# A change to a kernel

A Trainium2 kernel in raw Bass. Each change is traced through the code before it is run; then its result is given, and at the end why.

## The inputs

From the reference program:

~~~python
D_MODEL = 2048
BATCH = 1
SEQ = 256
DEPTH = 1
DEC_BATCH = 8
DEC_SEQ = 8
PAST_LEN = 256
PAGE_SIZE = 128
HEAD_DIM = 128
NSA_HEADS = 8
NSA_KV_HEADS = 2
NSA_GROUP = NSA_HEADS // NSA_KV_HEADS
CMP_LEN = 32
CMP_STRIDE = 16
SEL_BLOCK = 64
SEL_TOP_N = 16
WINDOW = 512
FORCE_BONUS = 1.0e4
MOBA_HEADS = 4
MOBA_BLOCK = 256
MOBA_TOP_K = 3
MEM_HEADS = 4
N_MEM = 256
NSA_Q_BLOCK = 64
MOBA_Q_BLOCK = 32
NSA_WIDTH = NSA_HEADS * HEAD_DIM
NSA_KV_WIDTH = NSA_KV_HEADS * HEAD_DIM
MOBA_WIDTH = MOBA_HEADS * HEAD_DIM
MEM_WIDTH = MEM_HEADS * HEAD_DIM
N_BRANCH = 3
IN_SPLITS = (NSA_WIDTH, 2 * NSA_KV_WIDTH, 2 * NSA_KV_WIDTH, 2 * NSA_KV_WIDTH, 3 * NSA_HEADS, NSA_WIDTH,
             MOBA_WIDTH, 2 * MOBA_WIDTH, MOBA_WIDTH, MEM_WIDTH, MEM_WIDTH, N_BRANCH * D_MODEL)
IN_WIDTH = sum(IN_SPLITS)
RMS_EPS = 1e-6
NEG_INF = -1e30
kernel_name = 'hybrid_nsa_moba_memory_step'
_drawn_inputs = setup_inputs
def setup_inputs(seed: int = 0) -> dict:
    key = jax.random.key(seed)
    ks = jax.random.split(key, 24)
    f32 = jnp.float32
    n_pages = PAST_LEN // PAGE_SIZE
    n_pool = (5 * DEC_BATCH * n_pages + 3) // 4
    win_rows = min(WINDOW, PAST_LEN)
    def nrm(k, shape, scale):
        return jax.random.normal(k, shape, f32) * scale
    page_table = jax.random.permutation(ks[0], n_pool)[:DEC_BATCH * n_pages].reshape(DEC_BATCH, n_pages).astype(jnp.int32)
    return {
        'x_prompt': nrm(ks[1], (BATCH, SEQ, D_MODEL), 1.0),
        'x_sample': nrm(ks[2], (DEC_BATCH, DEC_SEQ, D_MODEL), 1.0),
        'cache_cmp_kv': nrm(ks[3], (DEPTH, n_pool, PAGE_SIZE, 2, NSA_KV_HEADS, HEAD_DIM), 1.0),
        'cache_sel_kv': nrm(ks[4], (DEPTH, n_pool, PAGE_SIZE, 2, NSA_KV_HEADS, HEAD_DIM), 1.0),
        'cache_moba_kv': nrm(ks[5], (DEPTH, n_pool, PAGE_SIZE, 2, MOBA_HEADS, HEAD_DIM), 1.0),
        'cache_win_kv': nrm(ks[6], (DEPTH, DEC_BATCH, win_rows, 2, NSA_KV_HEADS, HEAD_DIM), 1.0),
        'cache_mem_kv': nrm(ks[7], (DEPTH, DEC_BATCH, N_MEM, 2, MEM_HEADS, HEAD_DIM), 1.0),
        'page_table': page_table,
        'mem_prompt': nrm(ks[8], (BATCH, N_MEM, D_MODEL), 1.0),
        'norm_g': 1.0 + nrm(ks[9], (DEPTH, D_MODEL), 0.1),
        'w_in': nrm(ks[10], (DEPTH, D_MODEL, IN_WIDTH), D_MODEL ** -0.5),
        'phi_pos': nrm(ks[11], (DEPTH, 2, CMP_LEN, HEAD_DIM), 0.1),
        'phi_w1': nrm(ks[12], (DEPTH, 2, CMP_LEN, HEAD_DIM, HEAD_DIM), (CMP_LEN * HEAD_DIM) ** -0.5),
        'phi_w2': nrm(ks[13], (DEPTH, 2, HEAD_DIM, HEAD_DIM), HEAD_DIM ** -0.5),
        'mem_norm_g': 1.0 + nrm(ks[14], (DEPTH, D_MODEL), 0.1),
        'w_mem_kv': nrm(ks[15], (DEPTH, D_MODEL, 2 * MEM_WIDTH), D_MODEL ** -0.5),
        'w_br_nsa': nrm(ks[16], (DEPTH, NSA_WIDTH, D_MODEL), NSA_WIDTH ** -0.5),
        'w_br_moba': nrm(ks[17], (DEPTH, MOBA_WIDTH, D_MODEL), MOBA_WIDTH ** -0.5),
        'w_br_mem': nrm(ks[18], (DEPTH, MEM_WIDTH, D_MODEL), MEM_WIDTH ** -0.5),
        'w_out': nrm(ks[19], (DEPTH, D_MODEL, D_MODEL), D_MODEL ** -0.5),
        'final_norm_g': 1.0 + nrm(ks[20], (D_MODEL,), 0.1),
    }
def setup_inputs(seed=0):
    import zlib
    import numpy as np
    out = dict(_drawn_inputs(seed))
    spreads = {}
    factors = {'phi_pos': 5.805}
    for name, (base, spread) in spreads.items():
        noise = np.random.default_rng([zlib.crc32(name.encode()), seed]).standard_normal(out[name].shape)
        drawn = base * np.exp(spread * noise) if base else spread * noise
        out[name] = jnp.asarray(drawn.astype(out[name].dtype))
    for name, factor in factors.items():
        out[name] = (out[name] * factor).astype(out[name].dtype)
    return out
~~~

## The kernel

This version passes the check below. Parts that the changes do not touch are left out, as marked.

~~~python
import numpy as np
import concourse.bass as bass
from concourse import mybir
from contextlib import ExitStack
P = 128
D_MODEL, SEQ, DEC_BATCH, DEC_SEQ, PAST, PAGE = 2048, 256, 8, 8, 256, 128
HD, NSA_H, GROUPS, MOBA_H, MEM_H, N_MEM = 128, 8, 2, 4, 4, 256
REP = NSA_H // GROUPS
CMP_LEN, CMP_STRIDE = 32, 16
N_CMP = SEQ // CMP_STRIDE - 1
EPS = 1e-6
NEG = -1e30
# ... lines 13 to 15 left out
HEADS = NSA_H + MOBA_H + MEM_H
# ... lines 17 to 22 left out
NG = 3 * NSA_H
# ... lines 24 to 54 left out
def build(nc, A):
    ctx = ExitStack()
    with ctx:
# ... lines 58 to 82 left out
        vis_cmp = fixed("vis_cmp", [P, 2, NSA_H])
# ... lines 84 to 199 left out
        (s_ready, vc_rdy, max_rdy, exp_done, p_ready, pt_ready, pt_copied, o_ready, o_copied, z_rdy, z_tanh, z_done, g0_rdy,
         smp_saved, pt_win_copied) = [sem(n) for n in ("s_ready vc_rdy max_rdy exp_done p_ready pt_ready pt_copied o_ready "
# ... lines 202 to 228 left out
        def _(sp):
# ... lines 230 to 296 left out
            for i in range(NSA_H):
                weight_tile(1, J_Z + i + 1)
                if i == NSA_H - 1:
                    sp.wait_ge(o_ready, NSA_H)
# ... lines 301 to 304 left out
                if i == NSA_H - 2:
                    sp.wait_ge(s_ready, 3 * NSA_H)
# ... lines 307 to 309 left out
                if i == NSA_H - 1:
# ... lines 311 to 328 left out
        def _(pool):
# ... lines 330 to 343 left out
            for k in range(3):
                for h in range(NSA_H):
# ... lines 346 to 375 left out
            pool.wait_ge(s_ready, 3 * NSA_H)
            for b in range(DEC_BATCH):
# ... lines 378 to 382 left out
                nc.gpsimd.tensor_copy(qb_pad[:, :, 0:DEC_SEQ], q_smp[:, b, NSA_H:HEADS, :]).then_inc(b_staged, 1)
                if b == 0:
                    pool.wait_ge(o_ready, NSA_H)
# ... lines 386 to 405 left out
        def _(act):
# ... lines 407 to 564 left out
            for i in range(NSA_H):
# ... lines 566 to 568 left out
                act.wait_ge(o_ready, i + 1)
                nc.scalar.activation(o_t[:, i, 0:SEQ], OB[:, 0:SEQ], ACT.Copy)
                nc.scalar.activation(o_t[:, i + NSA_H, 0:SEQ], OB[:, SEQ:2 * SEQ], ACT.Copy).then_inc(o_copied, 1)
                if i + 1 < NSA_H:
# ... lines 573 to 580 left out
            for b in range(DEC_BATCH):
# ... lines 582 to 586 left out
                nc.scalar.activation(o_t[:, NSA_H:HEADS, SEQ + b * DEC_SEQ:SEQ + (b + 1) * DEC_SEQ],
# ... lines 588 to 632 left out
        def _(dve):
# ... lines 634 to 760 left out
                    split_lo(u, k + (J_MEM + 3))
            for k in range(2):
                for u in range(2):
                    dve.wait_ge(mm_done[u], J_CMP + k + 2)
                    ch.link(nc.vector.tensor_tensor(kv_t[:, 2 * k + u, :], W[u][:, 0:TOK], inv[:], ALU.mult))
                    dve.sem_inc(w_free[u], 1)
                    rows = kv_t[:, 2 * k + u, 0:SEQ].rearrange("p (g n s) -> p g s n", g=PAGES, s=CMP_STRIDE)
                    nc.vector.tensor_copy(cmp_t[:, k, 2 * DEC_BATCH + u, :].rearrange("p (g s n) -> p g s n", g=PAGES, s=CMP_STRIDE),
                                          rows).then_inc(own_cmp, 1)
                    split_lo(u, J_CMP + k + 1)
            ch.settle()
            def query_tile(u, j, slot):
                dve.wait_ge(mm_done[u], j + 2)
                nc.vector.scalar_tensor_tensor(slot, W[u][:, 0:TOK], SCALE, inv[:], ALU.mult, ALU.mult).then_inc(w_free[u], 1)
                split_lo(u, j + 1)
            def cmp_low(c, q0, q1, count, half=None):
                src, high, dst = raw_blocks(c, q0, q1, half), high_blocks(q0, q1, half), low_blocks(c, q0, q1, half)
                dve.wait_ge(c_hi_rdy, count)
                nc.vector.tensor_tensor(dst, src, high.bitcast(f32), ALU.subtract).then_inc(c_lo_rdy, 1)
            with dve.Fori(0, J_PHI - J_Q - 2) as k:
                for u in range(2):
                    query_tile(u, k + J_Q, one(q_t, k * 2 + u))
            cmp_low(0, 0, 2 * FIRST_SEQS, 1)
            for u in range(2):
                query_tile(u, J_PHI - 2, q_t[:, 8 + u, :])
            cmp_low(0, 2 * FIRST_SEQS, 2 * SEQS + 1, 2)
            for u in range(2):
                query_tile(u, J_PHI - 1, q_t[:, 10 + u, :])
            def hidden_in(c):
                first, second = ((S0, P0), (S1, P1))[c]
                rows = hx[:, c, 0:270].rearrange("p (q n) -> p q n", n=N_CMP)
                ch.link(nc.vector.tensor_copy(st[:, c:c + 1], first[:, 288:289]))
                ch.link(nc.vector.tensor_scalar_add(rows, first[:, 0:288].rearrange("p (q n) -> p q n", n=CMP_STRIDE)[:, :, 0:N_CMP], st[:, c:c + 1]))
                ch.link(nc.vector.tensor_copy(st[:, c:c + 1], second[:, 289:290]))
                nc.vector.scalar_tensor_tensor(rows, second[:, 0:288].rearrange("p (q n) -> p q n", n=CMP_STRIDE)[:, :, 1:CMP_STRIDE],
                                               st[:, c:c + 1], rows, ALU.add, ALU.add).then_inc(hid_x, 1)
            def hidden_out(c):
                dve.wait_ge(hid_e, c + 1)
                ch.link(nc.vector.tensor_scalar(he[:, c, 0:270], he[:, c, 0:270], 0.5, 0.5, ALU.mult, ALU.add))
                nc.vector.tensor_tensor(hid[:, c, :], hx[:, c, 0:270], he[:, c, 0:270], ALU.mult).then_inc(hid_rdy, 1)
            for k in range(4):
                query_tile(0, J_PHI + k, q_t[:, 12 + k, :])
                if k == 1:
                    cmp_low(1, 0, 2 * SEQS + 1, 3, 0)
                dve.wait_ge(mm_done[1], J_PHI + k + 2)
                dve.sem_inc(w_free[1], 1)
                if k % 2 == 1:
                    hidden_in(k // 2)
                if k < 3:
                    split_lo(1, J_PHI + k + 1)
                if k == 1:
                    cmp_low(1, 0, 2 * SEQS + 1, 4, 1)
                if k % 2 == 1:
                    hidden_out(k // 2)
            for n in range(4):
                dve.wait_ge(v_hi_rdy, n + 1)
                nc.vector.tensor_tensor(w_lo[:, 1, 4 * n:4 * n + 4], raw[:, 1, 4 * n:4 * n + 4], w_hi[:, 1, 4 * n:4 * n + 4].bitcast(f32),
                                        ALU.subtract).then_inc(v_lo_rdy, 1)
            dve.wait_ge(v_lo_rdy, 4)
            dve.sem_inc(lo_ready[1], 1)
            dve.wait_ge(kc_done, 1)
            nc.vector.tensor_copy(kc[:].rearrange("p s n -> p (s n)"), S2[:, 0:270]).then_inc(kc_rdy, 1)
            dve.wait_ge(kv_out, 32)
            dve.wait_ge(smp_saved, 2)
            for g in range(GROUPS):
                own = S2[:, (2 * DEC_BATCH + g) * N_CMP:(2 * DEC_BATCH + g + 1) * N_CMP]
                nc.vector.tensor_copy(kv_t[:, 3 + g, TOK - N_CMP:TOK], own)
                nc.vector.tensor_copy(kv_t[:, 4 + g, SEQ:SEQ + N_CMP], own).then_inc(kc_rdy, 1)
            def prompt_softmax(i):
                slope = slopes[:, i:i + 1]
                slope_x = slopes[:, i + NSA_H:i + NSA_H + 1]
                dve.wait_ge(s_ready, i * 3 + 1)
                nc.vector.tensor_tensor(p_c[:, 0, 0:N_CMP], S0[:, 0:N_CMP], mask_cmp[:, 0, 0:N_CMP], ALU.add)
                ch.link(nc.vector.tensor_tensor(p_c[:, 1, 0:N_CMP], S0[:, 384 + N_CMP:384 + 2 * N_CMP], mask_cmp[:, 1, 0:N_CMP], ALU.add))
                nc.vector.reduce_max(nmx[:, 0:2], p_c[:, :, 0:N_CMP], AX, negate=True).then_inc(max_rdy, 1)
                ch.link(nc.vector.scalar_tensor_tensor(p_sel[:], dist[:, 128:512], slope, S0[:, N_CMP:384 + N_CMP], ALU.mult, ALU.add))
                nc.vector.reduce_max(nmx[:, 2:3], p_sel[:, 0:128], AX, negate=True)
                nc.vector.reduce_max(nmx[:, 3:4], p_sel[:, 128:384], AX, negate=True).then_inc(max_rdy, 1)
                dve.wait_ge(s_ready, i * 3 + 2)
                ch.link(nc.vector.scalar_tensor_tensor(p_win[:], dist[:, 128:512], slope, S1[:, 0:384], ALU.mult, ALU.add))
                nc.vector.reduce_max(nmx[:, 4:5], p_win[:, 0:128], AX, negate=True)
                nc.vector.reduce_max(nmx[:, 5:6], p_win[:, 128:384], AX, negate=True).then_inc(max_rdy, 1)
                if i % REP == 0:
                    nc.vector.tensor_copy(vc_g[0:N_CMP, :], S1[0:N_CMP, 384:512]).then_inc(vc_rdy, 1)
                dve.wait_ge(s_ready, i * 3 + 3)
                if i < MOBA_H:
                    ch.link(nc.vector.scalar_tensor_tensor(p_x[:].rearrange("p q n -> p (q n)")[:, 0:384],
                                                           dist[:, 128:512], slope_x, S2[:, 0:384], ALU.mult, ALU.add))
                    nc.vector.reduce_max(nmx[:, 6:7], cross_rows(i, 0), AX, negate=True)
                    nc.vector.reduce_max(nmx[:, 7:8], cross_rows(i, 1), AX, negate=True).then_inc(max_rdy, 1)
                else:
                    ch.link(nc.vector.scalar_tensor_tensor(p_x[:].rearrange("p q n -> p (q n)"),
                                                           dist[:], slope_x, S2[:],
                                                           ALU.mult, ALU.add))
                    nc.vector.reduce_max(nmx[:, 6:8], p_x[:], AX, negate=True).then_inc(max_rdy, 1)
                dve.wait_ge(exp_done, i * 8 + 6)
                ch.link(nc.vector.reciprocal(rsc[:, 0:6], sums[:, 0:6]))
                def scale_p(p, n, q, br):
                    return nc.vector.tensor_scalar(p, p, rsc[:, n:n + 1], gate_rows[:, q, i * 3 + br:i * 3 + br + 1],
                                                   ALU.mult, ALU.mult)
                scale_p(p_c[:, 0, 0:N_CMP], 0, 0, 0)
                scale_p(p_c[:, 1, 0:N_CMP], 1, 1, 0)
                scale_p(p_sel[:, 0:128], 2, 0, 1)
                scale_p(p_sel[:, 128:384], 3, 1, 1).then_inc(p_ready, 1)
                scale_p(p_win[:, 0:128], 4, 0, 2)
                scale_p(p_win[:, 128:384], 5, 1, 2).then_inc(p_ready, 1)
                dve.wait_ge(exp_done, i * 8 + 8)
                ch.link(nc.vector.reciprocal(rsc[:, 6:8], sums[:, 6:8]))
                nc.vector.tensor_scalar_mul(cross_rows(i, 0), cross_rows(i, 0), rsc[:, 6:7])
                nc.vector.tensor_scalar_mul(cross_rows(i, 1), cross_rows(i, 1), rsc[:, 7:8]).then_inc(p_ready, 1)
            def sample_softmax(b):
                dve.wait_ge(bs_ready, b * 3 + 1)
                nc.vector.reduce_max(nmx[0:64, 1:2], S0[0:64, 272:272 + N_CMP], AX, negate=True)
                ch.link(nc.vector.tensor_tensor_reduce(out=pb_nsa[:, 0:KEYS_S], in0=S0[:, 0:KEYS_S], in1=bias_nsa[:], scale=1.0,
                                                       scalar=NEG, op0=ALU.add, op1=ALU.max, accum_out=st[:, 2:3]))
                nc.vector.tensor_scalar_mul(nmx[:, 0:1], st[:, 2:3], -1.0).then_inc(bmax_rdy, 1)
                dve.wait_ge(bs_ready, b * 3 + 2)
                ch.link(nc.vector.tensor_tensor_reduce(out=pb_moba[:, 0:KEYS_S], in0=S1[:, 0:KEYS_S], in1=bias_moba[:], scale=1.0,
                                                       scalar=NEG, op0=ALU.add, op1=ALU.max, accum_out=st[:, 3:4]))
                nc.vector.tensor_scalar_mul(nmx[:, 2:3], st[:, 3:4], -1.0).then_inc(bmax_rdy, 1)
                dve.wait_ge(bs_ready, b * 3 + 3)
                if b == 0:
                    dve.wait_ge(new_zero, 1)
                nc.vector.tensor_copy(vs_new[32:32 + N_CMP, 0:2 * P], S2[32:32 + N_CMP, 256:512]).then_inc(bvc_rdy, 1)
                nc.vector.reduce_max(nmx[:, 3:4], S2[:, 0:N_MEM], AX, negate=True).then_inc(bmax_rdy, 1)
                dve.wait_ge(bexp_done, b * 4 + 2)
                nc.vector.reciprocal(rsc[:, 0:1], sums[:, 0:1])
                ch.link(nc.vector.reciprocal(rsc[0:64, 1:2], sums[0:64, 1:2]))
                nc.vector.tensor_scalar(pb_nsa[:, 0:KEYS_S], pb_nsa[:, 0:KEYS_S], rsc[:, 0:1], gate_smp[:, b:b + 1], ALU.mult, ALU.mult)
                nc.vector.tensor_scalar(pb_nsa[0:64, 288:288 + N_CMP], pb_nsa[0:64, 288:288 + N_CMP], rsc[0:64, 1:2], gate_smpc[:, b:b + 1],
                                        ALU.mult, ALU.mult).then_inc(bp_ready, 1)
                dve.wait_ge(bexp_done, b * 4 + 4)
                nc.vector.reciprocal(rsc[:, 2:3], sums[:, 2:3])
                ch.link(nc.vector.reciprocal(rsc[:, 3:4], sums[:, 3:4]))
                nc.vector.tensor_scalar_mul(pb_moba[:, 0:KEYS_S], pb_moba[:, 0:KEYS_S], rsc[:, 2:3]).then_inc(bp_ready, 1)
                nc.vector.tensor_scalar_mul(pb_mem[:], pb_mem[:], rsc[:, 3:4]).then_inc(bp_ready, 1)
            with dve.Fori(0, 3) as k:
                for u in range(2):
                    value_tile(u, k + J_V, k + 2, TOK, inv)
            dve.wait_ge(kv_out, 32)
            dve.wait_ge(hid_rdy, 2)
            nc.vector.memset(vc_g[:], 0.0).then_inc(pc_zero, 1)
            nc.vector.memset(p_c[:], 0.0).then_inc(pc_zero, 1)
            dve.wait_ge(pc_zero, 2)
            prompt_softmax(0)
            for u in range(2):
                value_tile(u, J_V + 3, 5, TOK, inv)
            for u in range(2):
                dve.wait_ge(v_out[u], 16 * 7)
            def z_scaled(u, i):
                dve.wait_ge(mm_done[u], i + (J_Z + 2))
                ch.link(nc.vector.tensor_tensor(z_t[:, i * 2 + u, :], W[u][:, 0:TOK], inv[:], ALU.mult))
                dve.sem_inc(w_free[u], 1)
                dve.sem_inc(z_rdy, 1)
                split_lo(u, i + (J_Z + 1))
            def z_gated(u, i):
                slot = z_t[:, i * 2 + u, :]
                dve.wait_ge(z_tanh, i * 2 + (u + 1))
                nc.vector.scalar_tensor_tensor(slot, z_tmp[:], 1.0, slot, ALU.add, ALU.mult).then_inc(z_done, 1)
            for i in range(NSA_H):
                dve.wait_ge(pt_ready, i * 3 + 1)
                nc.vector.tensor_copy(pt_ab[:, 0, :], P0[:]).then_inc(pt_copied, 1)
                dve.wait_ge(pt_ready, i * 3 + 3)
                cols = 384 if i < MOBA_H else 512
                nc.vector.tensor_copy(pt_x[:].rearrange("p n q -> p (n q)")[:, 0:cols], S2[:, 0:cols]).then_inc(pt_copied, 1)
                z_scaled(0, i)
                if i + 1 < NSA_H:
# ... lines 928 to 942 left out
            for b in range(DEC_BATCH):
# ... lines 944 to 957 left out
                nc.vector.tensor_tensor(o_t[:, 0:NSA_H, SEQ + b * DEC_SEQ:SEQ + (b + 1) * DEC_SEQ],
# ... lines 959 to 973 left out
            dve.wait_ge(o_copied, NSA_H)
# ... lines 975 to 1080 left out
        def _(pe):
# ... lines 1082 to 1208 left out
            def prompt_scores(i):
                g = i // REP
                flat = kv_t[:].rearrange("p a c -> p (a c)")
                k0 = (g + 4) * TOK
                c0 = N_CMP + P
                nc.tensor.matmul(S0[:, 0:c0], q_t[:, i, 0:P], flat[:, k0 - N_CMP:k0 + P], start=True, stop=True)
                nc.tensor.matmul(S0[:, c0:c0 + SEQ + N_CMP], q_t[:, i, P:SEQ], flat[:, k0:k0 + SEQ + N_CMP],
                                 start=True, stop=True).then_inc(s_ready, 1)
                nc.tensor.matmul(S1[:, 0:128], q_t[:, i, 0:P], kv_t[:, g + 6, 0:P], start=True, stop=True)
                mm = nc.tensor.matmul(S1[:, 128:384], q_t[:, i, P:SEQ], kv_t[:, g + 6, 0:SEQ], start=True, stop=True)
                if i % REP == 0:
                    mm = nc.tensor.matmul(S1[0:N_CMP, 384:512], hid[:, 1, (2 * DEC_BATCH + g) * N_CMP:(2 * DEC_BATCH + g + 1) * N_CMP],
                                          w_phi2[:, 1, :], start=True, stop=True)
                mm.then_inc(s_ready, 1)
                c1 = P if i < MOBA_H else SEQ
                if i >= MOBA_H:
                    nc.tensor.matmul(S2[:, 0:P], q_t[:, i + NSA_H, 0:P], kv_t[:, i + 8, P:SEQ], start=True, stop=True)
                nc.tensor.matmul(S2[:, c1 - P:c1], q_t[:, i + NSA_H, 0:P], kv_t[:, i + 8, 0:P], start=True, stop=True)
                nc.tensor.matmul(S2[:, c1:c1 + SEQ], q_t[:, i + NSA_H, P:SEQ], kv_t[:, i + 8, 0:SEQ],
                                 start=True, stop=True).then_inc(s_ready, 1)
# ... lines 1229 to 1248 left out
            def prompt_values(i):
                g = i // REP
                pe.wait_ge(pt_copied, i * 2 + 2)
# ... lines 1252 to 1267 left out
                else:
                    for kb in range(2):
                        mm = nc.tensor.matmul(OB[:, SEQ:2 * SEQ], v_rows[:, kb, (i + 4) * P:(i + 5) * P], pt_x[:, kb, :],
                                              start=(kb == 0), stop=(kb == 1))
                mm.then_inc(o_ready, 1)
            def sample_scores(b):
                pe.wait_ge(b_staged, b * 3 + 3)
                pe.wait_ge(kt_in, b * 96 + 96)
                for g in range(GROUPS):
                    nc.tensor.matmul(S0[32 * g:32 * g + 32, 272:272 + N_CMP], q_smp[:, b, REP * g:REP * g + REP, :].rearrange("p h t -> p (h t)"),
                                     kc[:, b * 2 + g, :], start=True, stop=True)
                for n in range(4):
                    g = n % 2
                    mm = nc.tensor.matmul(S0[32 * n:32 * n + 32, 0:KEYS_S], q_smp[:, b, REP * g:REP * g + REP, :].rearrange("p h t -> p (h t)"), kt_nsa[:, n, :],
                                          start=True, stop=True)
                mm.then_inc(bs_ready, 1)
                for h in range(MOBA_H):
                    mm = nc.tensor.matmul(S1[32 * h:32 * h + 32, 0:KEYS_S], qb_pad[:, h, :], kt_moba[:, h, :], start=True, stop=True)
                mm.then_inc(bs_ready, 1)
                for g in range(GROUPS):
                    h0 = (b * 2 + g) * N_CMP
                    nc.tensor.matmul(S2[32:32 + N_CMP, 256 + g * P:256 + (g + 1) * P], hid[:, 1, h0:h0 + N_CMP], w_phi2[:, 1, :],
                                     start=True, stop=True)
                for h in range(MEM_H):
                    mm = nc.tensor.matmul(S2[32 * h:32 * h + 32, 0:N_MEM], qb_pad[:, MOBA_H + h, :], kt_mem[:, h, :], start=True, stop=True)
                mm.then_inc(bs_ready, 1)
            def sample_turn(b):
                for n, (bk, p) in enumerate(((P0, pb_nsa), (P1, pb_moba), (S2, pb_mem))):
                    pe.wait_ge(bp_ready, b * 3 + (n + 1))
                    for m in range(3 if n < 2 else 2):
                        mm = nc.tensor.transpose(bk[:, m * P:(m + 1) * P], p[:, m * P:(m + 1) * P], ident[:])
                    mm.then_inc(bpt_ready, 1)
            def sample_values(b):
                pe.wait_ge(bpt_copied, b * 3 + 3)
                pe.wait_ge(vs_in, b * 112 + 112)
                pe.wait_ge(bvc_rdy, b + 1)
                if b == 0:
                    pe.wait_ge(o_copied, NSA_H)
                pe.wait_ge(bo_copied, 3 * b)
                for m in range(3):
                    for n in range(4):
                        vs = (vs_sel, vs_win)[n // 2]
                        r = slice(32 * n, 32 * n + 32)
                        if m < 2:
                            nc.tensor.matmul(OB[r, 0:P], ptb[0][:, m, r], vs[:, m, n % 2 * P:n % 2 * P + P], start=(m == 0), stop=False)
                        else:
                            nc.tensor.matmul(OB[r, 0:P], ptb[0][:, 2, r], vs_new[:, n * P:(n + 1) * P], start=False, stop=True)
                for m in range(3):
                    for n in range(4):
                        r = slice(32 * n, 32 * n + 32)
                        if m < 2:
                            nc.tensor.matmul(OB[r, P:2 * P], ptb[1][:, m, r], vs_moba[:, m, n * P:(n + 1) * P], start=(m == 0), stop=False)
                        else:
                            nc.tensor.matmul(OB[r, P:2 * P], ptb[1][:, 2, r], vs_new[:, (4 + n) * P:(5 + n) * P], start=False, stop=True)
                for m in range(2):
                    for n in range(4):
                        r = slice(32 * n, 32 * n + 32)
                        mm = nc.tensor.matmul(OB[r, 2 * P:3 * P], ptb_mem[:, m, r], vs_mem[:, m, n * P:(n + 1) * P],
                                              start=(m == 0), stop=(m == 1))
                mm.then_inc(brow_ready, 1)
            def sample_columns(b):
                pe.wait_ge(brow_copied, b + 1)
                for m in range(3):
                    mm = nc.tensor.transpose(OB[:, m * P:(m + 1) * P], o_rows[:, m, :], ident[:])
                mm.then_inc(bo_ready, 1)
            first_value_pair()
            with pe.Fori(1, 3) as k:
                value_pair(k)
            pe.wait_ge(kc_rdy, 3)
            prompt_scores(0)
            value_pair(3)
            for i in range(NSA_H):
                if i == 0:
                    part(0, J_Z, h_hi, h_lo, TOK, range(0, 3))
                    turn_pair(3)
                    part(0, J_Z, h_hi, h_lo, TOK, range(3, 9))
                    prompt_turn(0)
                    part(0, J_Z, h_hi, h_lo, TOK, range(9, KB))
                else:
                    part(0, i + J_Z, h_hi, h_lo, TOK, PART_A)
# ... lines 1348 to 1357 stand in the diff
            for b in range(DEC_BATCH):
                part(0, b + J_G0, h_hi, h_lo, TOK, PART_A)
                sample_turn(b)
                part(0, b + J_G0, h_hi, h_lo, TOK, PART_B)
                part(0, b + J_G0, h_hi, h_lo, TOK, PART_C)
                sample_values(b)
                if b + 1 < DEC_BATCH:
                    sample_scores(b + 1)
                part(1, b + J_G0, h_hi, h_lo, TOK, PART_A)
                sample_columns(b)
                part(1, b + J_G0, h_hi, h_lo, TOK, PART_B)
                part(1, b + J_G0, h_hi, h_lo, TOK, PART_C)
            for k in range(KB // 2):
                for br in range(2):
                    for u in range(2):
                        part(u, k * 3 + (J_MRG + br), h_hi, h_lo, TOK, ALL)
                for u in range(2):
                    banks = ((S0, S1, S2), (P0, P1, OB))[u]
                    j = k * 3 + (J_MRG + 2)
                    for bk, h0, h1 in ((banks[0], 0, 8), (banks[1], 8, 12), (banks[2], 12, 16)):
                        if k == 0 and u == 0:
                            for h in range(h0, h1, 2):
                                pe.wait_ge(oz_lo_rdy, h + 2)
                                part(u, j, oz_hi, oz_lo, TOK, range(h, h + 2), bk, h0, h1 - 1)
                        else:
                            part(u, j, oz_hi, oz_lo, TOK, range(h0, h1), bk, h0, h1 - 1)
            pe.wait_ge(mrg_lo_rdy, KB)
            part(0, J_OUT, mrg_hi, mrg_lo, TOK, range(0, KB - 1))
            pe.wait_ge(mrg_lo_rdy, KB + 1)
            part(0, J_OUT, mrg_hi, mrg_lo, TOK, range(KB - 1, KB))
            part(1, J_OUT, mrg_hi, mrg_lo, TOK, ALL)
            with pe.Fori(1, KB // 2 - 1) as k:
                for u in range(2):
                    part(u, k + J_OUT, mrg_hi, mrg_lo, TOK, ALL)
            def half_part(u, h, kbs):
                out = ((P0, P1), (S2, OB))[h][u][:, 0:TOK].rearrange("p (n c) -> p n c", n=2)
                for kb in kbs:
                    mm = nc.tensor.matmul(out, w_hi[:, u, kb, :], mrg_both[:, :, kb, h * HALF:(h + 1) * HALF], start=(kb == 0), stop=(kb == KB - 1))
                if kbs[-1] == KB - 1:
                    mm.then_inc(y_half, 1)
            def low_part(u):
                for kb in ALL:
                    mm = nc.tensor.matmul(W[u][:, 0:TOK], w_lo[:, u, kb, :], mrg_hi[:, kb, :], start=(kb == 0), stop=(kb == KB - 1))
                mm.then_inc(y_half, 1)
            firsts = (0, HALF - P)
            def factor_products(h):
                for n, (c0, c1) in enumerate(((0, P), (P, HALF))):
                    pe.wait_ge(y_turned, 2 * h + n + 1)
                    mm = nc.tensor.matmul((S1, P0)[h][:, c0:c1], ones[:], y_diag[:, n, P - (c1 - c0):P], start=True, stop=True)
                mm.then_inc(y_inv, 1)
            for u in range(2):
                pe.wait_ge(hi_ready[u], J_END)
                pe.wait_ge(w_free[u], J_END)
                half_part(u, 0, ALL)
                pe.wait_ge(lo_ready[u], J_END + 1)
                low_part(u)
            half_part(0, 1, range(0, 10))
            pe.wait_ge(y_pres, 1)
            for n, first in enumerate(firsts):
                mm = nc.tensor.matmul(S0[:, n:n + 1], y_sum[:, 0, first:first + P], ones[:, 0:1], start=True, stop=True, skip_group_check=True)
            mm.then_inc(y_ssd, 1)
            half_part(0, 1, range(10, KB))
            half_part(1, 1, range(0, 9))
            factor_products(0)
            half_part(1, 1, range(9, KB))
            pe.wait_ge(y_v, 1)
            pe.wait_ge(y_pres, 2)
            for n, first in enumerate(firsts):
                nc.tensor.matmul(S0[:, 256 + n:257 + n], y_sum[:, 1, first:first + P], ones[:, 0:1], start=(n == 0), stop=False, skip_group_check=True)
            pe.wait_ge(y_pres, 3)
            for n, first in enumerate(firsts):
                mm = nc.tensor.matmul(S0[:, 256 + n:257 + n], y_last[:, 3, first:first + P], ones[:, 0:1], start=False, stop=True, skip_group_check=True)
            mm.then_inc(y_ssd, 1)
            factor_products(1)
def kernel(**inputs):
    import concourse.bacc as bacc
    from concourse.bass_utils import run_bass_kernel_spmd
    a = {k: np.asarray(v) for k, v in inputs.items()}
    n_pool = a["cache_sel_kv"].shape[1]
    def tiles(m, c0, n):
# ... lines 1438 to 1463 left out
    vis = np.repeat(seen.any(1).astype(np.float32).reshape(2, P).T[:, :, None], NSA_H, 2)
    s_nsa = 2.0 ** (-8.0 * np.arange(1, NSA_H + 1) / NSA_H)
# ... lines 1466 to 1523 left out
~~~

## The check

Each version is built for the chip and then run in the instruction-level simulator with its race detector on. The run must end, and the outputs must be finite and agree with the reference within bounds. A version can fail by a data race, a semaphore race, a deadlock, NaN or inf, wrong values, a read of memory that it has not written, or a refusal by the build. The simulator fills memory that was never written with NaN and refuses most reads of bytes that still belong to an earlier tile.

## Change 1, to the kernel above

~~~diff
--- before.py
+++ after.py
@@ -1348,10 +1348,11 @@
                     prompt_turn(i)
                     part(0, i + J_Z, h_hi, h_lo, TOK, PART_B)
                     part(0, i + J_Z, h_hi, h_lo, TOK, PART_C)
+                if i + 1 < NSA_H:
+                    pe.wait_ge(pt_copied, i * 2 + 2)
+                    prompt_scores(i + 1)
                 prompt_values(i)
-                if i + 1 < NSA_H:
-                    prompt_scores(i + 1)
-                else:
+                if i + 1 == NSA_H:
                     pe.wait_ge(bias_in, 32)
                     sample_scores(0)
                 part(1, i + J_Z, h_hi, h_lo, TOK, ALL)
~~~

### Trace

1. The diff has one hunk, in the PE loop over `i in range(NSA_H)`.
 - Added: for i = 0..6, `pe.wait_ge(pt_copied, i * 2 + 2)` followed by `prompt_scores(i + 1)`, now before `prompt_values(i)`. It touches semaphores `pt_copied` and `s_ready`, and banks S0, S1, S2.
 - Removed: the same `prompt_scores(i + 1)` after `prompt_values(i)`.
 - Reworded: the `else` becomes `if i + 1 == NSA_H`, so i = 7 still runs values(7), the `bias_in` wait and `sample_scores(0)`. Shapes and indices stay the same.

2. Can the added wait be met? DVE increments `pt_copied` twice per trip, after `pt_ready` reaches 3i+1 and 3i+3. For i = 0 the PE needs 2, for i = 3 it needs 8, for i = 6 it needs 14. The turns for i come earlier on PE, and neither printed copy waits on values(i). `prompt_values` repeats the same wait. This step finds no cycle.

3. Does scores(i+1) overwrite S2 while the transposed probabilities are still there? DVE reads them with `nc.vector.tensor_copy(pt_x[:]..., S2[:, 0:cols]).then_inc(pt_copied, 1)`. That is the second increment of the trip, count 2i+2. The added wait covers exactly this read, and it closes S2.

4. Are S0 and S1 free? For trip 3, DVE reads S0 into `p_c` and `p_sel` and S1 into `p_win`; then its `reciprocal` and scaling follow the `exp_done` waits. The later `pt_copied` value 8 is posted from the same DVE stream, after those reads and their dependent results. The S1 read into `vc_g` happens only at i = 0 and 4, and posts `vc_rdy`. Since VectorE is strict FIFO, as the Trainium skill's PSUM page says, count 2i+2 stands behind them all. No bank conflict is visible here. Where P1 goes is in left-out lines, but scores(i+1) writes neither P0, P1 nor OB.

5. What did the old order protect besides PSUM? `s_ready` for head i+1 came from matmuls issued after values(i). MATMULs complete in program order on PE (TensorE page), so each such increment also told DVE that values(i) had finished reading SBUF. The new increments carry no such news. The SBUF buffers DVE writes in `prompt_softmax(i+1)` are `p_c`, `p_sel`, `p_win`, `p_x`, `nmx`, `rsc` and, when `i % REP == 0`, `vc_g`.

6. The p buffers: PE reads them in the turns, whose results have been copied before count 2i+2. `pt_ab` and `pt_x` are rewritten only after `pt_ready` of turn i+1, which PE issues after values(i). Those close on PE order.

7. `vc_g`: REP = 8/2 = 4, so it is written for heads 0 and 4. It is one buffer: `nc.vector.tensor_copy(vc_g[0:N_CMP, :], S1[0:N_CMP, 384:512]).then_inc(vc_rdy, 1)`, holding the compressed values of one group. The reader is the compressed branch of `prompt_values`, whose lines 1252 to 1267 are left out; the name, the `vc_rdy` semaphore and the per-group refill fit no other printed consumer. Heads 0..3 need group 0, heads 4..7 group 1.

8. Run trip i = 3. PE waits `pt_copied` >= 8 and issues scores(4): `s_ready` goes 12 to 13 after S0, to 14 after S1 (with the group 1 value product, since 4 % 4 == 0), to 15 after S2. Only then does it issue values(3), which still needs group 0 in `vc_g`. DVE in `prompt_softmax(4)` waits `s_ready` >= 13, does the cmp and sel maxima, waits >= 14, does the window maxima, and copies group 1 into `vc_g`. Neither wait covers values(3), and `o_ready` 4 is not among the printed waits.

9. Could another wait order it? The DVE trip prints `z_scaled(0, i)` before lines 928 to 942, which are left out; `mm_done[0]` there comes from part(0), ahead of values(3). A wait on `mm_done[1]` or a `z_tanh` posted after ACT's `o_ready` wait, placed before softmax(4), would order it. Those lines are not shown. Issuing scores before `part(1, ...)` suggests that the softmax is meant to overlap part 1, so such a wait first is unlikely. The suspicion stays open on the printed waits.

10. Other trips: scores(1..3) and scores(5..7) refill no `vc_g`. ACT waits `o_ready` i+1 before its next block; PE reaches values(i) without needing softmax(i+1), so no deadlock appears.

11. Ranking: the forecast is an unordered write and read of `vc_g` at the group change, DVE softmax(4) against PE values(3), reported by the race detector. Wrong values for head 3 would be the second symptom. The left-out DVE lines are the only escape.

Verdict before the run: it fails with a data race (chance of passing: 14 in 100).

### Result

The version failed with a data race.

~~~text
RaceCondition: Single-core race (core 0)
WRITE(vc_g_109) without proper synchronization with prior op READ(vc_g_109) which is PE instruction #2679, but this WRITE is only synchronized with PE instructions through #2671.
Prior Instruction I-6710 :  PE Matmult out=[dt.float32@bank7_set:[[512, 128], [1, 256]]] in=[dt.float32@pt_ab_107_set+384:[[1024, 128], [512, 2], [1, 128]], dt.float32@vc_g_109_set:[[128, 128], [1, 128]]] start_tensor_calc=False stop_tensor_calc=True tile_size=(128, 128) tile_position=(0, 0) 
Current Instruction I-3268 : DVE TensorCopy out=[dt.float32@vc_g_109_set:[[128, 15], [1, 128]]] in=[dt.float32@bank3_set+384:[[512, 15], [1, 128]]]  update:S[vc_rdy]++1
~~~

## Trying a fix

Steps 7 and 8 found this. PE #2679 is the matmul reading `vc_g` into bank7, in `prompt_values(3)`; the DVE `TensorCopy` from bank3+384 is the group 1 refill in `prompt_softmax(4)`, ordered only through PE #2671. The refill must wait for `o_ready` 4.

~~~diff
--- before.py
+++ after.py
@@ -842,4 +842,5 @@
                 nc.vector.reduce_max(nmx[:, 5:6], p_win[:, 128:384], AX, negate=True).then_inc(max_rdy, 1)
                 if i % REP == 0:
+                    dve.wait_ge(o_ready, i)
                     nc.vector.tensor_copy(vc_g[0:N_CMP, :], S1[0:N_CMP, 384:512]).then_inc(vc_rdy, 1)
                 dve.wait_ge(s_ready, i * 3 + 3)
~~~

At head 4 the wait needs `o_ready` 4, posted by the last matmul of `prompt_values(3)`, after its `vc_g` reads; at head 0 it needs 0. PE issues that product without needing softmax 4 on the printed lines, so a deadlock is unlikely. The main remaining risk is that `s_ready` 24 now comes before `prompt_values(6)`, while the SP and Pool streams wait on it before work in left-out lines. A buffer reused there could show a second race. Chance of passing: 80 in 100.

The patched version passed the check.

The run confirms that waiting for `o_ready` 4 before the refill removes the race, and that neither a deadlock nor a race behind `s_ready` 24 appears in the simulator; the patched version was not run on a chip. It cures the fault and keeps the whole reordering. It gives up some overlap at head 4: the refill and the DVE work queued behind it wait for `prompt_values(3)`. A second `vc_g` buffer, zeroed like the first, would be another remedy; it was not run.

## Why change 1 failed

In the passing kernel values(3) preceded scores(4) on PE, and matmuls complete in program order, so `s_ready` 14 also proved that the read was over. After the move, `s_ready` 14 is posted by a matmul issued before that read.

The rule comes from the message and the code; the Trainium skill's overview page states that engines are ordered only by semaphores. A chip would be exposed too: head 3 could multiply by group 1 values; how often is not run.

The trace in hindsight. The forecast was right, and step 8 decided it. Step 7 inferred the reader of `vc_g` from left-out lines; the message confirms it. Step 9 left open whether a hidden DVE wait gives the order; the message settles that none does. Step 4 closed S0 and S1, and step 10 the absence of a deadlock, without the left-out lines; the pass of the patched version supports both for the simulator. Step 6 says that the results of all the turns have been copied before count 2i+2, but the printed DVE copies behind that count take only P0 and S2. Its conclusion for the p buffers needs only that the second copy waits for `pt_ready` 3i+3, which the last turn posts after the reads.

To carry over. When a producer's matmuls are moved ahead of an older consumer on PE, list every buffer, in SBUF or PSUM, that the woken engines rewrite, including one refilled only every few heads such as `vc_g`, and check whether the old semaphore also stood for the end of the earlier read.
